# A change to a kernel

A Trainium2 kernel in Tile. Each change is traced through the code before it is run; then its result is given, and at the end why.

## The inputs

From the reference program:

~~~python
D_MODEL = 1024
BATCH = 1
SEQ = 512
DEPTH = 1
CHUNK = 64
MAX_STREAM_CHUNKS = 64
POOL_WINDOWS = (2, 4, 8, 16)
POOL_GROUPS = len(POOL_WINDOWS)
D_POOL = D_MODEL // 2
POOL_GW = D_POOL // POOL_GROUPS
D_CONV = D_MODEL // 2
CONV_WIDTH = 31
N_HEADS = 8
QK_NOPE = 64
QK_ROPE = 32
V_HEAD = 64
Q_LORA = 384
KV_LORA = 256
ROPE_THETA = 10000.0
Q_BLOCK = 128
N_BRANCH = 3
OFF_CONV = D_POOL
OFF_Q = OFF_CONV + 2 * D_CONV
OFF_KV = OFF_Q + Q_LORA
OFF_KR = OFF_KV + KV_LORA
OFF_GATE = OFF_KR + QK_ROPE
D_IN = OFF_GATE + N_BRANCH * D_MODEL
IN_SPLITS = (OFF_CONV, OFF_Q, OFF_KV, OFF_KR, OFF_GATE)
N_EXPERTS = 16
N_GROUPS = 4
EXPERTS_PER_GROUP = N_EXPERTS // N_GROUPS
TOPK_GROUPS = 1
TOP_K = 2
D_EXPERT = 512
MOE_BLOCK = 128
D_PLE = 256
DEEPNORM_ALPHA = (2 * DEPTH) ** 0.25
DEEPNORM_BETA = (8 * DEPTH) ** -0.25
LN_EPS = 1e-5
RMS_EPS = 1e-6
kernel_name = 'hybrid_pool_conv_mla_moe_deepnorm'
~~~

## The kernel

This version passes the check below. Parts that the changes do not touch are left out, as marked.

~~~python
# ... lines 1 to 5 stand in the diff
from concourse import mybir
from concourse._compat import with_exitstack
from concourse.masks import make_identity
F32 = mybir.dt.float32
F32R = mybir.dt.float32r
BF = mybir.dt.bfloat16
I32 = mybir.dt.int32
AF = mybir.ActivationFunctionType
OP = mybir.AluOpType
AX = mybir.AxisListType
PSUM = bass.MemoryType.PSUM
DRAM = bass.MemoryType.DRAM
P = 128
T = 512
D = 1024
KD = D // P
NT = T // P
NH = 8
E = 16
F = 512
CW = 31
ALPHA = 2.0 ** 0.25
LN_EPS = 1e-5
RMS_EPS = 1e-6
OFF_CONV = 512
OFF_Q = 1536
OFF_GATE = 2208
# ... lines 33 to 46 stand in the diff
def trunk_kernel(ctx: ExitStack, tc: tile.TileContext, a, out, dbg=None):
    nc = tc.nc
    dbg = dbg or {}
    def pool(stack, name, side="left", **kw):
        return stack.enter_context(tc.tile_pool(name=name, bufs=1, side=side, reuse_waits="tile", **kw))
    const = pool(ctx, "const")
    small = pool(ctx, "small")
    ring = pool(ctx, "ring")
    psum = pool(ctx, "psum", space=PSUM)
    dram = pool(ctx, "dram", space=DRAM)
    mix, mrg, late, late2 = ExitStack(), ExitStack(), ExitStack(), ExitStack()
    pers = pool(ctx, "pers")
    gen = pool(mix, "gen")
    right = pool(mrg, "right", side="right")
    h_d = dram.tile([T, D], F32, name="h_d")
    h1_d = dram.tile([T, D], F32, name="h1_d")
    mg_d = dram.tile([D, T], F32, name="mg_d")
    th_d = dram.tile([D, T], F32, name="th_d")
    acc_d = dram.tile([T + P, D], F32, name="acc_d")
    def unit(name, shape, dt=F32R):
        return gen.tile([P] + list(shape), dt, name=name, tag="u", bufs=NU)
    def punit(name, shape, dt=F32R):
        return pers.tile([P] + list(shape), dt, name=name, tag="v", bufs=NV)
    def runit(name, shape, dt=F32R):
        return right.tile([P] + list(shape), dt, name=name, tag="r", bufs=NR)
    def wide(name, n=T, dt=F32):
        return gen.tile([P, n], dt, name=name, tag="s", bufs=NS)
    def keep2k(name, n=T, dt=F32):
        return gen.tile([P, n], dt, name=name, tag="zc", bufs=6)
    def tiny(name, n, bufs=3, dt=F32):
        return small.tile([P, n], dt, name=name, bufs=bufs)
    def acc(name):
        return psum.tile([P, 512], F32, name=name, tag="acc", bufs=4)
    def trp(name, dt=F32):
        return psum.tile([P, 512], dt, name=name, tag="tr", bufs=2)
    def rows(v, i0, n):
        return bass.AP(tensor=v.tensor, offset=v.offset + i0 * P, ap=[[P, n], [1, P]])
    def bcast(v, off, n):
        return bass.AP(tensor=v.tensor, offset=v.offset + off, ap=[[0, P], [1, n]])
    def tok(v, tt, n, w):
        return bass.AP(tensor=v.tensor, offset=v.offset + tt * P * w, ap=[[w, P], [1, n]])
    def wsrc(v, off, ld, nk, ncol):
        return bass.AP(tensor=v.tensor, offset=v.offset + off, ap=[[ld, P], [P * ld, nk], [1, ncol]])
    def split(raw, hi, lo, scale=None):
        if scale is None:
            nc.scalar.activation(hi, raw, AF.Copy)
            nc.vector.tensor_tensor(out=lo, in0=raw, in1=hi.bitcast(F32), op=OP.subtract)
        else:
            nc.scalar.activation(hi, raw, AF.Copy, scale=scale)
            nc.vector.scalar_tensor_tensor(out=lo, in0=raw, scalar=scale, in1=hi.bitcast(F32),
                                           op0=OP.mult, op1=OP.subtract)
    def mm3(o, lhs, rhs, first, last):
        nc.tensor.matmul(o, lhs[0], rhs[0], start=first, stop=False)
        nc.tensor.matmul(o, lhs[0], rhs[1], start=False, stop=False)
        nc.tensor.matmul(o, lhs[1], rhs[0], start=False, stop=last)
    ALL = slice(None)
    def pair(hl, *idx):
        return hl[0][idx], hl[1][idx]
    chunks = []
# ... lines 106 to 120 stand in the diff
        nc.sync.dma_start(raw, wsrc(a[name], off, ld, nk, ncol))
        raws.append(raw)
    def emit_chunk():
        i = emitted[0]
        emitted[0] += 1
        key, alloc, gains = chunks[i][0], chunks[i][6], chunks[i][7]
        while len(raws) <= i:
# ... lines 128 to 134 stand in the diff
            for k in range(nk):
                split(raw[:, k, :], hl[0][:, k, :], hl[1][:, k, :], vcol(*gains[k]))
# ... lines 137 to 145 stand in the diff
        return gen.tile([P, D], BF, name="jk", tag="fa", bufs=1)[:, :n]
    def layer_stats(x, n):
        s1 = tiny("s1", 1)
        jk = junk(n)
        nc.scalar.activation(jk, x, AF.Copy, accum_out=s1)
        nm = tiny("nm", 1)
        nc.vector.tensor_scalar(nm, s1, -1.0 / n, None, op0=OP.mult)
        s2 = tiny("s2", 1)
        jk = junk(n)
        nc.scalar.activation(jk, x, AF.Square, bias=nm, accum_out=s2)
        ve = tiny("ve", 1)
        nc.vector.tensor_scalar(ve, s2, 1.0 / n, LN_EPS, op0=OP.mult, op1=OP.add)
        rs = tiny("rs", 1)
        nc.gpsimd.tensor_tensor(out=rs, in0=ve, in1=mhalf[:, :1], op=OP.pow)
        return nm, rs
    def layer_norm(x, g, b, parts=1):
        nm, rs = layer_stats(x, D)
        w = D // parts
        nc.vector.scalar_tensor_tensor(out=x[:, :w], in0=x[:, :w], scalar=nm, in1=g[:, :w], op0=OP.add, op1=OP.mult)
        for i in range(parts):
            c = sl(i, w)
            if i:
                nc.vector.scalar_tensor_tensor(out=x[:, c], in0=x[:, c], scalar=nm, in1=g[:, c],
                                               op0=OP.add, op1=OP.mult)
            nc.vector.scalar_tensor_tensor(out=x[:, c], in0=x[:, c], scalar=rs, in1=b[:, c],
                                           op0=OP.mult, op1=OP.add)
    def load_gb(g, b, alloc):
        r = []
        for n, v in (("lng", g), ("lnb", b)):
            t = alloc(n, [D], F32)
            nc.sync.dma_start(t, bcast(v, 0, D))
            r.append(t)
        return r
# ... lines 179 to 188 left out
    for tt in range(1, NT):
        load_x(tt)
    ident = const.tile([P, P], F32, name="ident")
    make_identity(nc, ident)
    mhalf = const.tile([P, 8], F32, name="mhalf")
# ... lines 194 to 199 left out
    for q in range(4):
        want(("lq", q), "w_in", OFF_Q + 2 * q * P * D_IN, D_IN, 2, 384,
             alloc=lambda nk, nc_: [punit(f"wlq{s}", [nk, nc_]) for s in range(2)])
    for q in range(3):
        want(("lk", q), "w_in", OFF_Q + 384 + 3 * q * P * D_IN, D_IN, min(3, KD - 3 * q), 288,
             alloc=lambda nk, nc_: [runit(f"wlk{s}", [nk, nc_]) for s in range(2)])
# ... lines 206 to 211 left out
    def want_gates(br, proj):
        for m in range(KD):
            want(("gl", br, m), "w_in", OFF_GATE + br * D + P * m, D_IN, KD, P)
            if proj and m % 2 == 0:
                want(("pj", br, m // 2), proj, P * m, D, 4, 256)
    want_qkv(0)
    want(("pw",), "pool_w", 0, P, 4, P)
    want_gates(0, "pool_proj")
    want_qkv(1)
    want_gates(1, None)
# ... lines 222 to 238 stand in the diff
        return hl[0][k // 2][:, k % 2, cols], hl[1][k // 2][:, k % 2, cols]
    def transpose_split(src, tt, hl):
        for q in range(4):
            pp = trp("tp")
            for k in range(2):
                nc.tensor.transpose(pp[:, sl(k)], src[:, sl(2 * q + k)], ident)
            split(pp[:, :256].rearrange("p (k c) -> p k c", k=2), hl[0][q][:, :, sl(tt)], hl[1][q][:, :, sl(tt)])
    hT = new_T("hT", unit)
    for tt in range(NT):
# ... lines 248 to 257 left out
    first = {}
    for key in (("ca", 0), ("cg", 0), ("ca", 1)):
        first[key] = (acc("c0"), take(key))
    for half in range(2):
        for ps, w in first.values():
# ... lines 263 to 268 left out
        nc.sync.dma_start(vr[o:o + n, :], rows(a[name], 0, n))
        vo[name] = o
        o += n
    nvec = o
# ... lines 273 to 288 stand in the diff
    nc.vector.tensor_scalar(dw[:, :, :CW], pd[:, :128].rearrange("p (m c) -> p m c", m=4)[:, :, :CW],
                            0.5, None, op0=OP.mult)
    def vcol(name, i, half=False):
        c = vo[name] + i
        return (vhalf if half else vec)[:, c:c + 1]
    def conv_tile(key):
        if key in first:
            return first[key][0]
        ps = acc("c1")
        w_in_tile(ps, take(key))
        return ps
    for m in range(4):
        pa = conv_tile(("ca", m))
        pg = conv_tile(("cg", m))
        th = wide("th")
        nc.scalar.activation(th, pg, AF.Tanh, scale=0.5)
# ... lines 305 to 321 left out
        for _ in range(n):
            next(tap_it, None)
    def conv_norm():
        nrm = []
        for tt in range(NT):
            pp = trp("cn")
            for m in range(4):
                nc.tensor.transpose(pp[:, sl(m)], cvs[m][:, sl(tt)], ident)
            nm, rs = layer_stats(pp, T)
# ... lines 331 to 335 left out
        hl = [[unit(f"cvh{s}{q}", [2, T]) for q in range(2)] for s in range(2)]
        for m in range(4):
            pp = trp("cb")
            for tt in range(NT):
                nc.tensor.transpose(pp[:, sl(tt)], nrm[tt][:, sl(m)], ident)
            th = wide("th")
            nc.scalar.activation(th, pp, AF.Tanh, scale=vcol("conv_ln_g", m, True), bias=vcol("conv_ln_b", m, True))
            uh = wide("uh")
            nc.scalar.activation(uh, pp, AF.Identity, scale=vcol("conv_ln_g", m, True),
                                 bias=vcol("conv_ln_b", m, True))
# ... lines 346 to 369 stand in the diff
        if lag:
# ... lines 371 to 378 stand in the diff
    nc.vector.tensor_scalar(sin2[:, :, 1, :], cs[:, 1], -1.0, None, op0=OP.mult)
    def rope(o, x, tt, n):
        c = cos2[:, tt:tt + 1]
        s = sin2[:, tt:tt + 1]
# ... lines 383 to 402 stand in the diff
        for k in range(KD):
            mm3(pq[:, :384], kT_of(hT, k, sl(tt)), pair(wlq[k // 2], ALL, k % 2, ALL), k == 0, k == KD - 1)
        for k in range(KD):
            mm3(pk[:, :288], kT_of(hT, k, sl(tt)), pair(wlk[k // 3], ALL, k % 3, ALL), k == 0, k == KD - 1)
        ss = tiny("ss", 2)
# ... lines 408 to 412 left out
        rr = tiny("rr2", 2)
# ... lines 414 to 426 left out
    for tt in range(NT):
# ... lines 428 to 451 left out
        ps = acc("pg")
# ... lines 453 to 455 left out
        ps = acc("pu")
# ... lines 457 to 493 left out
        for tt in range(NT):
# ... lines 495 to 507 left out
        nk = 2 * qp + 2
# ... lines 509 to 514 left out
            ps = psum.tile([P, 512], F32, name="sc", tag="sc", bufs=2)
# ... lines 516 to 535 left out
        po = psum.tile([P, 512], F32, name="po", tag="sc", bufs=2)
# ... lines 537 to 550 left out
        ps = acc("gl")
        w_in_tile(ps, take(("gl", br, m)))
        th = wide("th")
        nc.scalar.activation(th, ps, AF.Tanh, scale=0.5, bias=vcol("b_gate", br * KD + m, True))
        return th
    wp = {}
# ... lines 557 to 559 left out
        py = acc("y")
# ... lines 561 to 572 left out
        th = gate(0, m)
# ... lines 574 to 578 left out
    for m in range(KD):
        th = gate(1, m)
# ... lines 581 to 583 left out
    for m in range(KD):
        th = gate(2, m)
# ... lines 586 to 591 left out
    for m in range(KD):
        th = wide("thc")
        nc.gpsimd.dma_start(th, th_d[sl(m), :])
        project(1, m, lambda s, k: cvh[s][k // 2][:, k % 2, :], th, True)
        hi, lo = kT_of(mT, m, ALL)
        nc.scalar.activation(hi, th, AF.Copy, scale=0.5)
# ... lines 598 to 631 stand in the diff
    nc.gpsimd.memset(tri, 1.0)
    nc.gpsimd.affine_select(out=tri, in_=tri, compare_op=OP.is_gt, fill=0.0, base=0, pattern=[[1, P]],
                            channel_multiplier=-1)
    ones = rt("ones", P, dt=BF)
    nc.gpsimd.memset(ones, 1.0)
    tokid = rt("tokid", NT)
    nc.gpsimd.iota(tokid, pattern=[[P, NT]], base=-T, channel_multiplier=1, allow_small_or_imprecise_dtypes=True)
    slotf = rt("slotf", P)
# ... lines 640 to 655 stand in the diff
            mm3(ps[n, tt], kT_of(mT, 2 * q + k, sl(tt)), pair(w, ALL, k, ALL), q == 0 and k == 0, q == 3 and k == 1)
    def w_out_done(n, tt):
        hr = h1[tt][:, sl(n, 512)]
        nc.vector.scalar_tensor_tensor(out=hr, in0=hr, scalar=ALPHA, in1=ps[n, tt], op0=OP.mult, op1=OP.add)
    for tt in range(NT):
        ps[0, tt] = acc("wo")
    for q in range(4):
# ... lines 663 to 670 stand in the diff
            nc.tensor.transpose(pp[:, sl(tt)], pt[tt // 2][:, tt % 2, sl(k)], ident)
# ... lines 672 to 719 stand in the diff
    s4 = sel.rearrange("p t (g e) -> p (t g) e", e=4)
    pr6 = rt("pr6", NT * 4, 6)
    nc.vector.tensor_tensor(out=pr6[:, :, 0:3], in0=s4[:, :, 0:3], in1=s4[:, :, 1:4], op=OP.add)
    nc.vector.tensor_tensor(out=pr6[:, :, 3:5], in0=s4[:, :, 0:2], in1=s4[:, :, 2:4], op=OP.add)
    nc.vector.tensor_tensor(out=pr6[:, :, 5:6], in0=s4[:, :, 0:1], in1=s4[:, :, 3:4], op=OP.add)
    gs = rt("gs", NT, 4)
    nc.vector.tensor_reduce(out=gs.rearrange("p t g -> p (t g)"), in_=pr6, axis=AX.X, op=OP.max)
    def first_max(v, n, name, o=None):
        mx = rt(name + "m", NT)
        nc.vector.tensor_reduce(out=mx, in_=v, axis=AX.X, op=OP.max)
        if o is None:
            o = rt(name, NT, n)
        nc.vector.tensor_tensor(out=o, in0=v, in1=mx[:, :, None].to_broadcast([P, NT, n]), op=OP.is_equal)
        nc.vector.tensor_tensor(out=o, in0=o, in1=desc[:, None, :n].to_broadcast([P, NT, n]), op=OP.mult)
        nc.vector.tensor_reduce(out=mx, in_=o, axis=AX.X, op=OP.max)
# ... lines 735 to 748 stand in the diff
    first_max(selm, E, "oh0", oh[0])
    selm2 = rt("selm2", NT, E)
    nc.vector.scalar_tensor_tensor(out=selm2, in0=oh[0], scalar=-2e30, in1=selm, op0=OP.mult, op1=OP.add)
    first_max(selm2, E, "oh1", oh[1])
    ohb = rt("ohb", NT, E, dt=BF)
    nc.vector.tensor_tensor(out=ohb, in0=oh[0], in1=oh[1], op=OP.add)
    pps = trp("pos")
    for tt in range(NT):
# ... lines 757 to 762 stand in the diff
        nc.vector.tensor_tensor(out=tmpa, in0=aff, in1=oh[c], op=OP.mult)
        nc.vector.tensor_reduce(out=wts[:, :, c], in_=tmpa, axis=AX.X, op=OP.add)
    wsum = rt("wsum", NT)
    nc.vector.tensor_reduce(out=wsum, in_=wts, axis=AX.X, op=OP.add)
    nc.vector.reciprocal(wsum, wsum)
    nc.vector.tensor_tensor(out=wts, in0=wts, in1=wsum[:, :, None].to_broadcast([P, NT, 2]), op=OP.mult)
    for c in range(2):
        nc.vector.tensor_tensor(out=rv[c][:, :, 0, :], in0=oh[c], in1=tokid[:, :, None].to_broadcast([P, NT, E]),
                                op=OP.mult)
        nc.vector.tensor_tensor(out=rv[c][:, :, 1, :], in0=oh[c], in1=wts[:, :, c:c + 1].to_broadcast([P, NT, E]),
                                op=OP.mult)
    pos = rt("pos", NT, E)
# ... lines 775 to 781 stand in the diff
        nc.vector.tensor_reduce(out=pk_[:, :, c], in_=tmp, axis=AX.X, op=OP.add)
# ... lines 783 to 790 stand in the diff
    sv = rt("sv", 3, E)
    nc.vector.tensor_copy(sv.rearrange("p a e -> p (a e)"), pslot[:, :48])
    sif = rt("sif", E)
    nc.vector.tensor_scalar(sif, sv[:, 2, :], -1.0, 1.0, op0=OP.mult, op1=OP.add)
# ... lines 795 to 800 stand in the diff
    over = rt("over", E)
    nc.vector.tensor_scalar(over, pcn[:, :E], 128.0, None, op0=OP.is_gt)
    for j in (2, 3):
        nc.vector.scalar_tensor_tensor(out=over, in0=pcn[:, :E], scalar=128.0 * j, in1=over, op0=OP.is_gt, op1=OP.add)
    nov = rt("nov", 1)
# ... lines 806 to 820 stand in the diff
            pp = trp("tx")
            for k in range(4):
                nc.tensor.transpose(pp[:, sl(k)], xg[:, sl(4 * q + k)], ident)
            split(pp.rearrange("p (k c) -> p k c", k=4), xe[0][:, sl(q, 4), :], xe[1][:, sl(q, 4), :])
        return xe
    def up_proj(xe, w_up, up, count):
# ... lines 827 to 890 stand in the diff
    def extra_block(i, cum, cume, eid, lane):
        def st(n, *s, dt=F32):
            return moe.tile([P] + list(s), dt, name=n, tag="x" + n, bufs=1)
# ... lines 894 to 906 left out
        pslot = trp("slot")
        for c in range(2):
            for tt in range(NT):
                hit = st("hit", E)
                nc.vector.tensor_tensor(out=hit, in0=oh[c][:, tt, :], in1=es, op=OP.mult)
                rv = st("rvx", 3)
# ... lines 913 to 917 left out
                av = st("av", P)
                nc.vector.tensor_scalar(av, slotf, sp, None, op0=OP.is_equal)
                nc.tensor.matmul(pslot[:, :3], av, rv, start=(c == 0 and tt == 0), stop=(c == 1 and tt == NT - 1))
        sx = st("sx", 3)
# ... lines 922 to 924 left out
        nc.vector.scalar_tensor_tensor(out=sf, in0=sf, scalar=trash, in1=sx[:, 0:1], op0=OP.mult, op1=OP.add)
        si = st("si", 1, dt=I32)
        nc.vector.tensor_scalar(si, sf, float(T), None, op0=OP.add)
        bu = st("bu", 1)
        nc.vector.tensor_scalar(bu, er[:, 0:1], float(D), lane, op0=OP.mult, op1=OP.add)
# ... lines 930 to 939 stand in the diff
            eid = rt("eid", E)
            nc.gpsimd.iota(eid, pattern=[[1, E]], base=0, channel_multiplier=0, allow_small_or_imprecise_dtypes=True)
            lane = rt("lane", 1)
            nc.gpsimd.iota(lane, pattern=[[0, 1]], base=0, channel_multiplier=1, allow_small_or_imprecise_dtypes=True)
            cume = rt("cume", E)
            nc.vector.tensor_copy(cume[:, 0:1], over[:, 0:1])
            for j in range(1, E):
# ... lines 947 to 991 stand in the diff
        nc.scalar.activation(yl[0][:, n, :], dn[n], AF.Copy, scale=wl)
        nc.vector.scalar_tensor_tensor(out=yl[1][:, n, :], in0=dn[n], scalar=wl, in1=yl[0][:, n, :].bitcast(F32),
                                       op0=OP.mult, op1=OP.subtract)
    overflow()
    def final_psum(tt, n):
# ... lines 997 to 1000 left out
        return psum.tile([P, 512], F32, name="fin", tag="sc", bufs=2)
    def final_sum(tt):
        po = [final_psum(tt, n) for n in range(2)]
        s1 = tiny("s1h", 2)
        for n in range(2):
# ... lines 1006 to 1017 stand in the diff
        s2 = tiny("s2h", 2)
        for n in range(2):
            nc.scalar.activation(junk(T), po[n], AF.Square, bias=nm, accum_out=s2[:, n:n + 1])
# ... lines 1021 to 1027 stand in the diff
        ve = tiny("ve", 1)
        nc.vector.tensor_scalar(ve, s2[:, 0:1], s2[:, 1:2], 1.0 / D, op0=OP.add, op1=OP.mult)
        nc.vector.tensor_scalar(ve, ve, LN_EPS, None, op0=OP.add)
        rs = tiny("rs", 1)
        nc.gpsimd.tensor_tensor(out=rs, in0=ve, in1=mhalf[:, :1], op=OP.pow)
# ... lines 1033 to 1039 stand in the diff
    fst = [final_sum(0), final_sum(1)]
    frs = [final_scale(0)]
    for tt in range(1, NT):
        if tt + 1 < NT:
            fst.append(final_sum(tt + 1))
# ... lines 1045 to 1066 left out
~~~

## The check

Each version is built for the chip and then run in the instruction-level simulator with its race detector on. The run must end, and the outputs must be finite and agree with the reference within bounds. A version can fail by a data race, a semaphore race, a deadlock, NaN or inf, wrong values, a read of memory that it has not written, or a refusal by the build. The simulator fills memory that was never written with NaN and refuses most reads of bytes that still belong to an earlier tile. Tile gives a tile its slot at its first write; tiles of one tag take their slots in the order in which the code first writes them, while other ready work may be reordered; a deadlock over slots is found when the kernel is built.

## Change 1, to the kernel above

~~~diff
--- before.py
+++ after.py
@@ -1,5 +1,6 @@
 import itertools
 import math
+from collections import deque
 from contextlib import ExitStack
 import concourse.bass as bass
 import concourse.tile as tile
@@ -33,14 +34,17 @@
 D_IN = 5280
 SCALE = 96 ** -0.5
 NEG = -1e30
-PLO = (0, 256, 512, 768, 1024)
-NU = 12
-NV = 11
+NU = 13
+NV = 10
+NR2 = 0
+NR3 = 4
+NP2 = 3
+NP3 = 2
+LA = 3
+UA = 3
 NR = 8
 NS = 6
-NX = 3
 PLE_AT = (1, 3)
-NR3 = 1
 def sl(i, n=P):
     return slice(i * n, (i + 1) * n)
 @with_exitstack
@@ -106,15 +110,12 @@
     ready = {}
     def want(key, name, off, ld, nk, ncol, alloc=None, gains=None):
         chunks.append((key, name, off, ld, nk, ncol, alloc, gains))
-    def ring_hl(nk, ncol):
-        return [ring.tile([P, nk, ncol], F32R, name=n, tag=n, bufs=3) for n in ("whi", "wlo")]
     raws = []
-    raw_limit = [0]
     emitted = [0]
     def raw_tile(key, shape):
-        if key[0] in ("wo", "pg", "pp"):
-            return punit("raw", shape, F32)
         return gen.tile([P] + shape, F32, name="raw", tag="raw", bufs=3)
+    def next_hl(nk, ncol):
+        return [ring.tile([P, nk, ncol], F32R, name=n, tag=n, bufs=3) for n in ("whi", "wlo")]
     def emit_raw():
         key, name, off, ld, nk, ncol = chunks[len(raws)][:6]
         raw = raw_tile(key, [nk, ncol])
@@ -128,7 +129,7 @@
             emit_raw()
         raw = raws[i]
         nk, ncol = raw.shape[1:]
-        hl = (alloc or ring_hl)(nk, ncol)
+        hl = (alloc or next_hl)(nk, ncol)
         if gains is None:
             split(raw, hl[0], hl[1])
         else:
@@ -137,9 +138,9 @@
         ready[key] = hl
     def take(key, ahead=2):
         i = next(i for i, c in enumerate(chunks) if c[0] == key)
-        while emitted[0] < min(i + 1 + ahead, len(chunks)):
+        while emitted[0] < min(i + 1 + ahead, half_chunks):
             emit_chunk()
-        while len(raws) < min(i + 4, raw_limit[0]):
+        while len(raws) < min(i + 4, half_chunks):
             emit_raw()
         return ready.pop(key)
     def junk(n):
@@ -222,17 +223,30 @@
     want_gates(2, "mla_proj")
     for m in range(0, KD, 2):
         want(("pj", 1, m // 2), "conv_proj", P * m, D, 4, 256)
+    half_chunks = len(chunks)
     for n in range(2):
         for q in range(4):
-            want(("wo", n, q), "w_out", 2 * q * P * D + 512 * n, D, 2, 512,
-                 alloc=(lambda nk, nc_: [res.tile([P, nk, nc_], F32R, name=f"wres{s}", bufs=1) for s in range(2)])
-                 if (n, q) == (1, 3) else None)
-    for q in range(4):
-        if q == 2:
-            raw_limit[0] = len(chunks)
+            want(("wo", n, q), "w_out", 2 * q * P * D + 512 * n, D, 2, 512)
+    def want_ple(q):
         for j in range(2):
-            want(("pg", q, j), "ple_gate", PLO[q] + 4 * j * P * D, D, 4, PLO[q + 1] - PLO[q])
-        want(("pp", q), "ple_proj", PLO[q], D, 2, PLO[q + 1] - PLO[q])
+            want(("pg", q, j), "ple_gate", 256 * q + 4 * j * P * D, D, 4, 256)
+        want(("pp", q), "ple_proj", 256 * q, D, 2, 256)
+    def want_expert(part, e, n):
+        nk = 4 if part == "xu" else 2
+        for q in range(nk):
+            want((part, e, n, q), {"xu": "exp_w_up", "xd": "exp_w_down"}[part],
+                 e * 2 * nk * P * D + 2 * q * P * D + 512 * n, D, 2, 512)
+    want_ple(0)
+    want_ple(1)
+    want_expert("xu", 0, 0)
+    for e in range(E):
+        want_expert("xu", e, 1)
+        if e + 1 < E:
+            want_expert("xu", e + 1, 0)
+        for n in range(2):
+            want_expert("xd", e, n)
+        if e in PLE_AT:
+            want_ple(2 + PLE_AT.index(e))
     def new_T(name, alloc):
         return [[alloc(f"{name}{s}{q}", [2, T]) for q in range(KD // 2)] for s in range(2)]
     def kT_of(hl, k, cols):
@@ -273,16 +287,16 @@
     dwr = gen.tile([32, 512], F32, name="dwr", tag="s", bufs=NS)
     nc.sync.dma_start(dwr[:CW, :], bass.AP(tensor=a["conv_dw"].tensor, offset=a["conv_dw"].offset,
                                               ap=[[512, CW], [1, 512]]))
-    pos_i = small.tile([P, NT], I32, name="pos_i", bufs=1)
+    pos_i = gen.tile([P, NT], I32, name="pos_i", bufs=1)
     nc.sync.dma_start(pos_i, bass.AP(tensor=a["positions"].tensor, offset=a["positions"].offset,
                                        ap=[[1, P], [P, NT]]))
-    vec = const.tile([P, nvec], F32, name="vec")
+    vec = gen.tile([P, nvec], F32, name="vec", bufs=1)
     pv = trp("pv")
     nc.tensor.transpose(pv[:, :nvec], vr[:nvec, :], ident[:nvec, :nvec])
     nc.vector.tensor_copy(vec, pv[:, :nvec])
-    vhalf = const.tile([P, nvec], F32, name="vhalf")
+    vhalf = gen.tile([P, nvec], F32, name="vhalf", bufs=1)
     nc.vector.tensor_scalar(vhalf, vec, 0.5, None, op0=OP.mult)
-    dw = const.tile([P, 4, 32], F32, name="dw")
+    dw = gen.tile([P, 4, 32], F32, name="dw", bufs=1)
     pd = trp("pd")
     for m in range(4):
         nc.tensor.transpose(pd[:, m * 32:m * 32 + CW], dwr[:CW, sl(m)], ident[:CW, :CW])
@@ -346,24 +360,30 @@
             nc.vector.scalar_tensor_tensor(out=uh, in0=th, scalar=1.0, in1=uh, op0=OP.add, op1=OP.mult)
             split(uh, hl[0][m // 2][:, m % 2, :], hl[1][m // 2][:, m % 2, :])
         return hl
-    posf = const.tile([P, NT], F32, name="posf")
+    def zero_acc(zr):
+        nc.gpsimd.memset(zr, 0.0)
+        for i in range(NT + 1):
+            nc.gpsimd.dma_start(acc_d[sl(i), :].rearrange("p (n c) -> p n c", n=2),
+                                zr[:, None, :].to_broadcast([P, 2, 512]))
+    zero_acc(wide("zr"))
+    posf = gen.tile([P, NT], F32, name="posf", bufs=1)
     nc.vector.tensor_copy(posf, pos_i)
-    invf = const.tile([P, 16], F32, name="invf")
+    invf = gen.tile([P, 16], F32, name="invf", bufs=1)
     for j in range(16):
         nc.gpsimd.memset(invf[:, j:j + 1], float(10000.0 ** (-j / 16.0)))
-    ang = const.tile([P, NT, 16], F32, name="ang")
+    ang = gen.tile([P, NT, 16], F32, name="ang", bufs=1)
     for tt in range(NT):
         nc.vector.tensor_scalar(ang[:, tt, :], invf, posf[:, tt:tt + 1], None, op0=OP.mult)
-    cs = const.tile([P, 2, NT, 16], F32, name="cs")
+    cs = gen.tile([P, 2, NT, 16], F32, name="cs", bufs=1)
     c1 = 6.28125
     c2 = 0.0019350051879882812
     c3 = 2.0 * math.pi - c1 - c2
     magic = 12582912.0
     for s, (turn, lag) in enumerate(((0.25, 0.5 * math.pi), (0.0, 0.0))):
-        kk = small.tile([P, NT, 16], F32, name="kk", bufs=2)
+        kk = gen.tile([P, NT, 16], F32, name="kk", bufs=2)
         nc.vector.tensor_scalar(kk, ang, 1.0 / (2.0 * math.pi), turn, op0=OP.mult, op1=OP.add)
         nc.vector.tensor_scalar(kk, kk, magic, magic, op0=OP.add, op1=OP.subtract)
-        rr = small.tile([P, NT, 16], F32, name="rr", bufs=2)
+        rr = gen.tile([P, NT, 16], F32, name="rr", bufs=2)
         nc.vector.scalar_tensor_tensor(out=rr, in0=kk, scalar=-c1, in1=ang, op0=OP.mult, op1=OP.add)
         nc.vector.scalar_tensor_tensor(out=rr, in0=kk, scalar=-c2, in1=rr, op0=OP.mult, op1=OP.add)
         nc.vector.scalar_tensor_tensor(out=rr, in0=kk, scalar=-c3, in1=rr, op0=OP.mult, op1=OP.add)
@@ -371,8 +391,8 @@
             nc.vector.tensor_scalar(rr, rr, lag, None, op0=OP.add)
         nc.vector.tensor_scalar(rr, rr, 3.1415925, -3.1415925, op0=OP.min, op1=OP.max)
         nc.scalar.activation(cs[:, s], rr, AF.Sin)
-    cos2 = const.tile([P, NT, 2, 16], F32, name="cos2")
-    sin2 = const.tile([P, NT, 2, 16], F32, name="sin2")
+    cos2 = gen.tile([P, NT, 2, 16], F32, name="cos2", bufs=1)
+    sin2 = gen.tile([P, NT, 2, 16], F32, name="sin2", bufs=1)
     for j in range(2):
         nc.vector.tensor_copy(cos2[:, :, j, :], cs[:, 0])
     nc.vector.tensor_copy(sin2[:, :, 0, :], cs[:, 1])
@@ -383,20 +403,20 @@
         if n > 1:
             c = c.to_broadcast([P, n, 2, 16])
             s = s.to_broadcast([P, n, 2, 16])
-        ta = small.tile([P, n, 2, 16], F32, name="ropea", tag=f"ropea{n}", bufs=2)
-        tb = small.tile([P, n, 2, 16], F32, name="ropeb", tag=f"ropeb{n}", bufs=2)
+        ta = gen.tile([P, n, 2, 16], F32, name="ropea", tag=f"ropea{n}", bufs=2)
+        tb = gen.tile([P, n, 2, 16], F32, name="ropeb", tag=f"ropeb{n}", bufs=2)
         nc.vector.tensor_tensor(out=ta, in0=x, in1=c, op=OP.mult)
         nc.vector.tensor_tensor(out=tb, in0=x, in1=s, op=OP.mult)
         nc.vector.tensor_tensor(out=o[:, :, 0, :], in0=ta[:, :, 0, :], in1=tb[:, :, 1, :], op=OP.add)
         nc.vector.tensor_tensor(out=o[:, :, 1, :], in0=ta[:, :, 1, :], in1=tb[:, :, 0, :], op=OP.add)
-    rcnt = const.tile([P, 16], F32, name="rcnt")
+    rcnt = gen.tile([P, 16], F32, name="rcnt", bufs=1)
     nc.gpsimd.iota(rcnt, pattern=[[1, 16]], base=1, channel_multiplier=0,
                    allow_small_or_imprecise_dtypes=True)
     nc.vector.reciprocal(rcnt, rcnt)
     wlq = [take(("lq", q)) for q in range(4)]
     wlk = [take(("lk", q)) for q in range(3)]
-    cT = [(unit if k < 4 else punit)(f"cT{k}", [2, T]) for k in range(5)]
-    krot = const.tile([P, NT, 1, 2, 16], F32, name="krot")
+    cT = [unit(f"cT{k}", [2, T]) for k in range(5)]
+    krot = gen.tile([P, NT, 1, 2, 16], F32, name="krot", bufs=1)
     def latents(tt):
         pq = acc("pq")
         pk = acc("pk")
@@ -598,34 +618,63 @@
         nc.vector.scalar_tensor_tensor(out=lo, in0=th, scalar=0.5, in1=hi.bitcast(F32),
                                        op0=OP.mult, op1=OP.subtract)
     mix.close()
+    manual = ExitStack()
+    manual.enter_context(tc.manual_schedule())
+    resid = pool(ctx, "resid")
     moe = pool(ctx, "moe")
     lateA = pool(late, "lateA")
     res = pool(late2, "res")
     def lunit(name, shape, dt=F32R):
         return lateA.tile([P] + list(shape), dt, name=name, bufs=1)
     def wide(name, n=T, dt=F32):
-        return moe.tile([P, n], dt, name=name, tag="s", bufs=4)
+        return moe.tile([P, n], dt, name=name, tag="s", bufs=3)
     def junk(n):
-        return moe.tile([P, D], BF, name="jk", tag="s", bufs=4)[:, :n]
+        return moe.tile([P, D], BF, name="jk", tag="s", bufs=3)[:, :n]
     def rt(n, *s, dt=F32):
         return moe.tile([P] + list(s), dt, name=n, bufs=1)
-    zr = wide("zr")
-    nc.gpsimd.memset(zr, 0.0)
-    for n in range(2):
-        nc.gpsimd.dma_start(acc_d[T:T + P, sl(n, 512)], zr)
-    gb1 = load_gb(a["ln1_g"], a["ln1_b"], lambda n, s_, dt: res.tile([P] + s_, dt, name=n, bufs=1))
-    h1T = new_T("h1T", lunit)
+    raw_slots = deque([(pers, "v", NV)] * NV + [(moe, "mr2", NR2)] * NR2)
+    hl_slots = deque([(ring, ("whi", "wlo"), 3)] * 3 + [(res, ("rhi", "rlo"), NP2)] * NP2)
+    def raw_tile(key, shape):
+        pl, tag, n = raw_slots[0]
+        raw_slots.rotate(-1)
+        return pl.tile([P] + shape, F32, name="raw", tag=tag, bufs=n)
+    def next_hl(nk, ncol):
+        pl, tags, n = hl_slots[0]
+        hl_slots.rotate(-1)
+        return [pl.tile([P, nk, ncol], F32R, name=t, tag=t, bufs=n) for t in tags]
+    def prefetch():
+        while len(raws) < min(emitted[0] + len(raw_slots), len(chunks)):
+            emit_raw()
+    def take(key, ahead=None):
+        i = next(i for i, c in enumerate(chunks) if c[0] == key)
+        while emitted[0] < min(i + 1 + (LA if ahead is None else ahead), len(chunks)):
+            emit_chunk()
+            prefetch()
+        return ready.pop(key)
+    def gather(si, xg):
+        nc.gpsimd.indirect_dma_start(out=xg, out_offset=None, in_=h1_d[:, :],
+                                     in_offset=bass.IndirectOffsetOnAxis(ap=si, axis=0),
+                                     bounds_check=T - 1, oob_is_err=False)
+        return xg
+    first_raws = emitted[0] + 8
+    while len(raws) < first_raws:
+        emit_raw()
     h1 = []
     for tt in range(NT):
-        h1.append(res.tile([P, D], F32, name=f"h1{tt}", bufs=1))
+        h1.append(resid.tile([P, D], F32, name=f"h1{tt}", bufs=1))
         nc.gpsimd.dma_start(h1[tt], h_d[sl(tt), :])
-    pT = [lunit(f"pT{s}", [2, T]) for s in range(2)]
+    gb1 = load_gb(a["ln1_g"], a["ln1_b"], lambda n, s_, dt: res.tile([P] + s_, dt, name=n, bufs=1))
+    rw = rt("rw", KD, E)
+    nc.sync.dma_start(rw, wsrc(a["w_router"], 0, E, KD, E))
     pt = [wide(f"pt{j}").rearrange("p (t c) -> p t c", t=2) for j in range(2)]
     for j in range(2):
         nc.sync.dma_start(pt[j], bass.AP(tensor=a["p"].tensor, offset=a["p"].offset + j * 2 * P * 256,
                                          ap=[[256, P], [P * 256, 2], [1, 256]]))
     rbias = rt("rbias", E)
     nc.sync.dma_start(rbias, bcast(a["router_bias"], 0, E))
+    prefetch()
+    h1T = [lunit(f"h1T{s_}", [KD, T]) for s_ in range(2)]
+    pT = [lunit(f"pT{s_}", [2, T]) for s_ in range(2)]
     desc = rt("desc", E)
     nc.gpsimd.iota(desc, pattern=[[-1, E]], base=E, channel_multiplier=0, allow_small_or_imprecise_dtypes=True)
     tri = rt("tri", P, dt=BF)
@@ -640,16 +689,6 @@
     nc.gpsimd.iota(slotf, pattern=[[1, P]], base=0, channel_multiplier=0, allow_small_or_imprecise_dtypes=True)
     trash = rt("trash", 1)
     nc.gpsimd.iota(trash, pattern=[[0, 1]], base=0, channel_multiplier=1, allow_small_or_imprecise_dtypes=True)
-    rw = rt("rw", KD, E)
-    nc.sync.dma_start(rw, wsrc(a["w_router"], 0, E, KD, E))
-    rwh, rwl = rt("rwh", KD, E, dt=F32R), rt("rwl", KD, E, dt=F32R)
-    split(rw, rwh, rwl)
-    aff = rt("aff", NT, E)
-    def logits(tt):
-        lg = psum.tile([P, 512], F32, name="lg", tag="sc", bufs=2)[:, :E]
-        for k in range(KD):
-            mm3(lg, kT_of(h1T, k, sl(tt)), (rwh[:, k, :], rwl[:, k, :]), k == 0, k == KD - 1)
-        nc.scalar.activation(aff[:, tt, :], lg, AF.Tanh, scale=0.5)
     ps = {}
     def w_out_tiles(n, q, tt, w):
         for k in range(2):
@@ -663,8 +702,8 @@
         w = take(("wo", 0, q))
         for tt in range(NT):
             w_out_tiles(0, q, tt, w)
-    for tt in range(NT):
-        w_out_done(0, tt)
+    rwh, rwl = rt("rwh", KD, E, dt=F32R), rt("rwl", KD, E, dt=F32R)
+    split(rw, rwh, rwl)
     for k in range(2):
         pp = trp("pp")
         for tt in range(NT):
@@ -672,48 +711,93 @@
         nc.scalar.activation(pT[0][:, k, :], pp, AF.Copy, scale=0.5)
         nc.vector.scalar_tensor_tensor(out=pT[1][:, k, :], in0=pp, scalar=0.5, in1=pT[0][:, k, :].bitcast(F32),
                                        op0=OP.mult, op1=OP.subtract)
+    for tt in range(NT):
+        w_out_done(0, tt)
     w2 = [take(("wo", 1, q), 3 - q) for q in range(4)]
-    def norm1(tt):
-        ps[1, tt] = acc("wo")
-        for q in range(4):
-            w_out_tiles(1, q, tt, w2[q])
+    plg = psum.tile([P, 512], F32, name="lg", tag="sc", bufs=2)[:, :NT * E]
+    aff = rt("aff", NT, E)
+    stats = {}
+    def norm_sums(tt):
         w_out_done(1, tt)
-        layer_norm(h1[tt], *gb1)
+        s1 = tiny("s1", 1)
+        nc.scalar.activation(junk(D), h1[tt], AF.Copy, accum_out=s1)
+        nm = tiny("nm", 1)
+        nc.vector.tensor_scalar(nm, s1, -1.0 / D, None, op0=OP.mult)
+        s2 = tiny("s2", 1)
+        nc.scalar.activation(junk(D), h1[tt], AF.Square, bias=nm, accum_out=s2)
+        nc.vector.scalar_tensor_tensor(out=h1[tt], in0=h1[tt], scalar=nm, in1=gb1[0], op0=OP.add, op1=OP.mult)
+        ve = tiny("ve", 1)
+        nc.vector.tensor_scalar(ve, s2, 1.0 / D, LN_EPS, op0=OP.mult, op1=OP.add)
+        rs = tiny("rs", 1)
+        nc.gpsimd.tensor_tensor(out=rs, in0=ve, in1=mhalf[:, :1], op=OP.pow)
+        nc.vector.scalar_tensor_tensor(out=h1[tt], in0=h1[tt], scalar=rs, in1=gb1[1], op0=OP.mult, op1=OP.add)
         nc.gpsimd.dma_start(h1_d[sl(tt), :], h1[tt])
         dump("h1", tt, h1[tt])
-    norm1(0)
-    for tt in range(1, NT):
-        norm1(tt)
-        transpose_split(h1[tt - 1], tt - 1, h1T)
-        logits(tt - 1)
-    transpose_split(h1[3], 3, h1T)
+    def h1_T(tt):
+        for q in range(2):
+            pp = trp("tp")
+            for k in range(4):
+                nc.tensor.transpose(pp[:, sl(k)], h1[tt][:, sl(4 * q + k)], ident)
+            split(pp.rearrange("p (k c) -> p k c", k=4), h1T[0][:, sl(q, 4), sl(tt)], h1T[1][:, sl(q, 4), sl(tt)])
+    def logits(tt):
+        for k in range(KD):
+            mm3(plg[:, sl(tt, E)], (h1T[0][:, k, sl(tt)], h1T[1][:, k, sl(tt)]), (rwh[:, k, :], rwl[:, k, :]),
+                k == 0, k == KD - 1)
+    pw_ = {}
+    def ple_weights(q):
+        for j in range(2):
+            pw_[q, j] = take(("pg", q, j), 1 - j)
+        pw_[q, 2] = take(("pp", q), 0)
+    def ple_mm(q, tt):
+        pg = acc("plg")[:, :256]
+        for k in range(KD):
+            mm3(pg, (h1T[0][:, k, sl(tt)], h1T[1][:, k, sl(tt)]), pair(pw_[q, k // 4], ALL, k % 4, ALL),
+                k == 0, k == KD - 1)
+        pe = acc("pe")[:, :256]
+        for k in range(2):
+            mm3(pe, (pT[0][:, k, sl(tt)], pT[1][:, k, sl(tt)]), pair(pw_[q, 2], ALL, k, ALL), k == 0, k == 1)
+        th = moe.tile([P, 256], F32, name="eth", bufs=3)
+        nc.scalar.activation(th, pg, AF.Tanh, scale=0.5)
+        return q, tt, th, pe
+    def ple_add(q, tt, th, pe):
+        nc.vector.scalar_tensor_tensor(out=th, in0=th, scalar=1.0, in1=pe, op0=OP.add, op1=OP.mult)
+        hr = h1[tt][:, sl(q, 256)]
+        nc.vector.scalar_tensor_tensor(out=hr, in0=hr, scalar=ALPHA, in1=th, op0=OP.mult, op1=OP.add)
+    def w_out_row(tt, qs):
+        for q in qs:
+            if q == 0:
+                ps[1, tt] = acc("wo")
+            w_out_tiles(1, q, tt, w2[q])
+    w_out_row(0, range(4))
+    norm_sums(0)
+    w_out_row(1, range(4))
+    norm_sums(1)
+    w_out_row(2, range(2))
+    h1_T(0)
+    w_out_row(2, range(2, 4))
+    norm_sums(2)
+    logits(0)
+    w_out_row(3, range(2))
+    h1_T(1)
+    w_out_row(3, range(2, 4))
+    norm_sums(3)
     mrg.close()
+    logits(1)
+    ple_weights(0)
+    e0 = ple_mm(0, 0)
+    h1_T(2)
+    ple_add(*e0)
+    e0 = ple_mm(0, 1)
+    h1_T(3)
+    logits(2)
+    ple_add(*e0)
+    e0 = ple_mm(0, 2)
+    ple_weights(1)
     logits(3)
-    ples = []
-    def ple_store():
-        for tt, q, th in ples:
-            nc.gpsimd.dma_start(acc_d[sl(tt), PLO[q]:PLO[q + 1]], th, accum_op=OP.add)
-        ples.clear()
-    def ple(q):
-        n = PLO[q + 1] - PLO[q]
-        w = [take(("pg", q, j), 0) for j in range(2)]
-        wp = take(("pp", q), 0)
-        for tt in range(NT):
-            ps = acc("plg")[:, :n]
-            for k in range(KD):
-                mm3(ps, kT_of(h1T, k, sl(tt)), pair(w[k // 4], ALL, k % 4, ALL), k == 0, k == KD - 1)
-            th = wide("th", n)
-            nc.scalar.activation(th, ps, AF.Tanh, scale=0.5)
-            pe = psum.tile([P, 512], F32, name="pe", tag="sc", bufs=2)[:, :n]
-            for k in range(2):
-                mm3(pe, (pT[0][:, k, sl(tt)], pT[1][:, k, sl(tt)]), pair(wp, ALL, k, ALL), k == 0, k == 1)
-            nc.vector.scalar_tensor_tensor(out=th, in0=th, scalar=1.0, in1=pe, op0=OP.add, op1=OP.mult)
-            ples.append((tt, q, th))
-    for tt in range(NT):
-        nc.scalar.activation(h1[tt], h1[tt], AF.Copy, scale=ALPHA)
-        nc.gpsimd.dma_start(acc_d[sl(tt), :], h1[tt])
-    late2.close()
-    moer = pool(ctx, "moer", side="right")
+    nc.scalar.activation(aff.rearrange("p t e -> p (t e)"), plg, AF.Tanh, scale=0.5)
+    ple_add(*e0)
+    e3 = ple_mm(0, 3)
+    f0 = ple_mm(1, 0)
     nc.vector.tensor_scalar(aff, aff, 1.0, 0.5, op0=OP.add, op1=OP.mult)
     sel = rt("sel", NT, E)
     nc.vector.tensor_tensor(out=sel, in0=aff, in1=rbias[:, None, :].to_broadcast([P, NT, E]), op=OP.add)
@@ -735,14 +819,14 @@
         nc.vector.tensor_tensor(out=o, in0=desc[:, None, :n].to_broadcast([P, NT, n]),
                                 in1=mx[:, :, None].to_broadcast([P, NT, n]), op=OP.is_equal)
         return o
-    keep = first_max(gs, 4, "keep")
+    kept = first_max(gs, 4, "keep")
     selm = rt("selm", NT, E)
     sm4 = selm.rearrange("p t (g e) -> p (t g) e", e=4)
     def per_expert(v):
         return v.rearrange("p t g -> p (t g)")[:, :, None].to_broadcast([P, NT * 4, 4])
-    nc.vector.tensor_tensor(out=sm4, in0=s4, in1=per_expert(keep), op=OP.mult)
+    nc.vector.tensor_tensor(out=sm4, in0=s4, in1=per_expert(kept), op=OP.mult)
     off = rt("off", NT, 4)
-    nc.vector.tensor_scalar(off, keep, 1.0, 1e30, op0=OP.subtract, op1=OP.mult)
+    nc.vector.tensor_scalar(off, kept, 1.0, 1e30, op0=OP.subtract, op1=OP.mult)
     nc.vector.tensor_tensor(out=sm4, in0=sm4, in1=per_expert(off), op=OP.add)
     rv = [rt(f"rv{c}", NT, 3, E) for c in range(2)]
     oh = [rv[c][:, :, 2, :] for c in range(2)]
@@ -757,6 +841,7 @@
         o = pps[:, sl(tt, E)]
         for t2 in range(tt + 1):
             nc.tensor.matmul(o, tri if t2 == tt else ones, ohb[:, t2, :], start=t2 == 0, stop=t2 == tt)
+    f1 = ple_mm(1, 1)
     wts = rt("wts", NT, 2)
     tmpa = rt("tmpa", NT, E)
     for c in range(2):
@@ -775,7 +860,6 @@
     nc.vector.tensor_copy(pos.rearrange("p t e -> p (t e)"), pps[:, :NT * E])
     pk_ = rt("pk", NT, 2)
     tmp = rt("tmpw", NT, E)
-    pslot = trp("slot")
     avs = []
     for c in range(2):
         nc.vector.tensor_tensor(out=tmp, in0=pos, in1=oh[c], op=OP.mult)
@@ -783,8 +867,14 @@
         av = wide("av").rearrange("p (t s) -> p t s", t=NT)
         nc.vector.tensor_tensor(out=av, in0=slotf[:, None, :].to_broadcast([P, NT, P]),
                                 in1=pk_[:, :, c:c + 1].to_broadcast([P, NT, P]), op=OP.is_equal)
+        avs.append(av)
+    ple_add(*e3)
+    ple_add(*f0)
+    f2 = ple_mm(1, 2)
+    pslot = trp("slot")
+    for c in range(2):
         for tt in range(NT):
-            nc.tensor.matmul(pslot[:, :48], av[:, tt, :], rv[c][:, tt].rearrange("p a e -> p (a e)"),
+            nc.tensor.matmul(pslot[:, :48], avs[c][:, tt, :], rv[c][:, tt].rearrange("p a e -> p (a e)"),
                              start=(c == 0 and tt == 0), stop=(c == 1 and tt == NT - 1))
     gidx = rt("gidx", E, dt=I32)
     nc.vector.tensor_scalar(gidx, pslot[:, :E], float(T), None, op0=OP.add)
@@ -795,6 +885,11 @@
     nc.vector.scalar_tensor_tensor(out=sif, in0=sif, scalar=trash, in1=sv[:, 0, :], op0=OP.mult, op1=OP.add)
     sidx = rt("sidx", E, dt=I32)
     nc.vector.tensor_scalar(sidx, sif, float(T), None, op0=OP.add)
+    xg = moe.tile([P, D], F32, name="xg", bufs=1)
+    nc.gpsimd.memset(xg, 0.0)
+    gather(gidx[:, 0:1], xg)
+    ple_add(*f1)
+    f3 = ple_mm(1, 3)
     pcn = trp("cnt")
     for tt in range(NT):
         nc.tensor.matmul(pcn[:, :E], ones, ohb[:, tt, :], start=tt == 0, stop=tt == NT - 1)
@@ -806,15 +901,8 @@
     nc.vector.tensor_reduce(out=nov, in_=over, axis=AX.X, op=OP.add)
     novi = rt("novi", 1, dt=I32)
     nc.vector.tensor_copy(novi, nov)
-    xgs = [moer.tile([P, D], F32, name=f"xg{i}", bufs=1) for i in range(2)]
-    for x in xgs:
-        nc.gpsimd.memset(x, 0.0)
-    xg_next = itertools.cycle(xgs)
-    def gather(si, xg):
-        nc.gpsimd.indirect_dma_start(out=xg, out_offset=None, in_=h1_d[:, :],
-                                     in_offset=bass.IndirectOffsetOnAxis(ap=si, axis=0),
-                                     bounds_check=T - 1, oob_is_err=False)
-        return xg
+    ple_add(*f2)
+    ple_add(*f3)
     def flip(xg):
         xe = [moer.tile([P, KD, P], F32R, name=f"xe{s}", bufs=2) for s in range(2)]
         for q in range(2):
@@ -827,64 +915,43 @@
         for _ in range(count):
             k, n, w = next(w_up)
             mm3(up[n], pair(xe, ALL, k, ALL), w, k == 0, k == KD - 1)
-    def up_start(e, xe):
-        up = [acc("up") for _ in range(2)]
-        w_up = stream(a["exp_w_up"], e * D * D, KD)
-        up_proj(xe, w_up, up, KD)
-        return up, w_up, xe
     def glu(up):
         s = wide("s")
         nc.scalar.activation(s, up[0], AF.Silu)
         nc.vector.tensor_tensor(out=s, in0=s, in1=up[1], op=OP.mult)
         return s
-    def down_proj(s, w_dn):
+    def act_T(s):
         pp = trp("ta")
         for k in range(4):
             nc.tensor.transpose(pp[:, sl(k)], s[:, sl(k)], ident)
         ae = [moer.tile([P, 4, P], F32R, name=f"ae{s_}", bufs=1) for s_ in range(2)]
         split(pp.rearrange("p (k c) -> p k c", k=4), ae[0], ae[1])
+        return ae
+    def down_proj(ae, w_dn):
         dn = [psum.tile([P, 512], F32, name="dn", tag="sc", bufs=2) for _ in range(2)]
         for k, n, w in w_dn:
             mm3(dn[n], pair(ae, ALL, k, ALL), w, k == 0, k == 3)
         return dn
     def scatter(dn, wt, si):
-        yb = moer.tile([P, D], F32, name="yb", bufs=2)
+        yb = moer.tile([P, D], F32, name="yb", bufs=1)
         for n in range(2):
             nc.scalar.activation(yb[:, sl(n, 512)], dn[n], AF.Copy, scale=wt)
         nc.gpsimd.indirect_dma_start(out=acc_d[:, :], out_offset=bass.IndirectOffsetOnAxis(ap=si, axis=0),
                                      in_=yb, in_offset=None, compute_op=OP.add)
-    counth = [0]
-    raw_slots = [(pers, "v", NV), (moe, "mr2", 2), (moer, "mr3", 1)]
-    raw_turn = []
-    def mraw_tile(shape):
-        if not raw_turn:
-            raw_turn.extend(r for r in raw_slots for _ in range(r[2]))
-        pl, tag, n = raw_turn.pop(0)
-        return pl.tile([P] + shape, F32, name="mraw", tag=tag, bufs=n)
-    def moe_hl():
-        i = counth[0] % (3 + NX)
-        counth[0] += 1
-        if i < 3:
-            return ring_hl(2, 512)
-        return [moer.tile([P, 2, 512], F32R, name=n, bufs=NX) for n in ("xhi", "xlo")]
-    def stream(v, off, nk):
-        for n in range(2):
-            for q in range(nk // 2):
-                raw = mraw_tile([2, 512])
-                nc.sync.dma_start(raw, wsrc(v, off + 2 * q * P * D + 512 * n, D, 2, 512))
-                hl = moe_hl()
-                split(raw, hl[0], hl[1])
-                for k in range(2):
-                    yield 2 * q + k, n, pair(hl, ALL, k, ALL)
+    def stream(key, n, first, last, ahead=None):
+        for q in range(first, last):
+            w = take(key + (n, q), ahead)
+            for k in range(2):
+                yield 2 * q + k, n, pair(w, ALL, k, ALL)
     def row_stream(v, base, nk):
         for k in range(nk):
-            raw = mraw_tile([2, 512])
+            raw = raw_tile(None, [2, 512])
             ix = small.tile([P, 1], I32, name="ix", bufs=4)
             nc.vector.tensor_scalar(ix, base, float(k * P), None, op0=OP.add)
             nc.gpsimd.indirect_dma_start(out=raw.rearrange("p n c -> p (n c)"), out_offset=None,
                                          in_=v.rearrange("l e k n -> (l e k) n"),
                                          in_offset=bass.IndirectOffsetOnAxis(ap=ix, axis=0))
-            hl = moe_hl()
+            hl = next_hl(2, 512)
             split(raw, hl[0], hl[1])
             for n in range(2):
                 yield k, n, pair(hl, ALL, n, ALL)
@@ -930,10 +997,10 @@
         bd = st("bd", 1)
         nc.vector.tensor_scalar(bd, er[:, 0:1], float(F), lane, op0=OP.mult, op1=OP.add)
         up = [acc("up") for _ in range(2)]
-        xg = mraw_tile([D])
+        xg = raw_tile(None, [D])
         nc.gpsimd.memset(xg, 0.0)
         up_proj(flip(gather(si, xg)), row_stream(a["exp_w_up"], bu, KD), up, 2 * KD)
-        scatter(down_proj(glu(up), row_stream(a["exp_w_down"], bd, 4)), sx[:, 1:2], si)
+        scatter(down_proj(act_T(glu(up)), row_stream(a["exp_w_down"], bd, 4)), sx[:, 1:2], si)
     def overflow():
         n_extra = nc.values_load(novi[0:1, 0:1], min_val=0, max_val=7)
         with tc.If(n_extra > 0):
@@ -947,45 +1014,59 @@
                 nc.vector.tensor_tensor(out=cume[:, j:j + 1], in0=cume[:, j - 1:j], in1=over[:, j:j + 1], op=OP.add)
             cum = rt("cum", E)
             nc.vector.tensor_tensor(out=cum, in0=cume, in1=over, op=OP.subtract)
+            zero_acc(wide("zr"))
             for i in range(7):
                 extra_block(i, cum, cume, eid, lane)
             final_loads()
     def final_loads():
         for tt in range(NT):
-            nc.sync.dma_start(fin[tt], acc_d[sl(tt), :])
-    xg = [gather(gidx[:, e:e + 1], next(xg_next)) for e in range(2)]
-    ple(0)
-    ple(1)
-    ple_store()
-    cur = up_start(0, flip(xg[0]))
+            nc.gpsimd.dma_start(h1[tt], acc_d[sl(tt), :], accum_op=OP.add)
+    late2.close()
+    for i in range(NP2):
+        hl_slots.remove((res, ("rhi", "rlo"), NP2))
+    moer = pool(ctx, "moer", side="right")
+    hl_slots.extendleft([(moer, ("xhi", "xlo"), NP3)] * NP3)
+    raw_slots.extendleft([(moer, "mr3", NR3)] * NR3)
+    def up_part(e, n, first, last):
+        if (n, first) == (0, 0):
+            ups[e] = [acc("up") for _ in range(2)]
+        up_proj(xes[e], stream(("xu", e), n, first, last), ups[e], 2 * (last - first))
+    ups, xes = {}, {}
+    xes[0] = flip(xg)
+    gather(gidx[:, 1:2], xg)
+    up_part(0, 0, 0, 4)
     for e in range(E):
-        up, w_up, xe = cur
+        more = e + 1 < E
+        if more:
+            xes[e + 1] = flip(xg)
         if e + 2 < E:
-            xg.append(gather(gidx[:, e + 2:e + 3], next(xg_next)))
-        if e + 1 < E:
-            xe2 = flip(xg[e + 1])
-        up_proj(xe, w_up, up, KD)
-        s = glu(up)
-        if e + 1 < E:
-            cur = up_start(e + 1, xe2)
-        dn = down_proj(s, stream(a["exp_w_down"], e * F * D, 4))
-        if e + 1 < E:
+            gather(gidx[:, e + 2:e + 3], xg)
+        up_part(e, 1, 0, 4)
+        s = glu(ups[e])
+        if more:
+            up_part(e + 1, 0, 0, UA)
+        ae = act_T(s)
+        if more:
+            up_part(e + 1, 0, UA, 4)
+        dn = down_proj(ae, itertools.chain(stream(("xd", e), 0, 0, 2), stream(("xd", e), 1, 0, 2)))
+        if more:
             scatter(dn, sv[:, 1, e:e + 1], sidx[:, e:e + 1])
         if e in PLE_AT:
-            ple(2 + PLE_AT.index(e))
-            ple_store()
+            q = 2 + PLE_AT.index(e)
+            ple_weights(q)
+            for tt in range(NT):
+                ple_add(*ple_mm(q, tt))
         if e == PLE_AT[1]:
             late.close()
             lateB = pool(ctx, "lateB")
-            raw_slots.append((lateB, "mr4", NR3))
             toks = wide("toks")
             nc.gpsimd.iota(toks, pattern=[[1, T]], base=-T, channel_multiplier=0,
                            allow_small_or_imprecise_dtypes=True)
             last_hit = lateB.tile([P, T], F32R, name="last_hit", bufs=1)
             nc.vector.tensor_scalar(last_hit, toks, sv[:, 0, E - 1:E], None, op0=OP.is_equal)
             gb2 = load_gb(a["ln2_g"], a["ln2_b"], lambda n, s_, dt: lateB.tile([P] + s_, dt, name=n, bufs=1))
+    manual.close()
     wl = sv[:, 1, E - 1:E]
-    fin = [lateB.tile([P, D], F32, name=f"fin{tt}", bufs=1) for tt in range(NT)]
     final_loads()
     yl = [lateB.tile([P, 2, 512], F32R, name=f"yl{s_}", bufs=1) for s_ in range(2)]
     for n in range(2):
@@ -1006,12 +1087,12 @@
             for s_ in range(2):
                 nc.tensor.matmul(po[n], last_hit[:, sl(tt)], yl[s_][:, n, :], start=s_ == 0, stop=tt == 0 and s_ == 1)
             if tt == 0:
-                hr = fin[tt][:, sl(n, 512)]
+                hr = h1[tt][:, sl(n, 512)]
                 nc.vector.scalar_tensor_tensor(out=hr, in0=po[n], scalar=1.0, in1=hr, op0=OP.mult, op1=OP.add,
                                                accum_out=s1[:, n:n + 1])
                 po[n] = hr
             else:
-                nc.tensor.matmul(po[n], ident, fin[tt][:, sl(n, 512)], start=False, stop=True)
+                nc.tensor.matmul(po[n], ident, h1[tt][:, sl(n, 512)], start=False, stop=True)
                 nc.scalar.activation(junk(T), po[n], AF.Copy, accum_out=s1[:, n:n + 1])
         nm = tiny("nm", 1)
         nc.vector.tensor_scalar(nm, s1[:, 0:1], s1[:, 1:2], -1.0 / D, op0=OP.add, op1=OP.mult)
@@ -1021,7 +1102,7 @@
         return po, nm, s2
     def final_scale(tt):
         po, nm, s2 = fst[tt]
-        r = fin[tt]
+        r = h1[tt]
         for n in range(2):
             nc.vector.scalar_tensor_tensor(out=r[:, sl(n, 512)], in0=po[n], scalar=nm, in1=gb2[0][:, sl(n, 512)],
                                            op0=OP.add, op1=OP.mult)
@@ -1033,7 +1114,7 @@
         return rs
     def final_store(tt, rs):
         for n in range(2):
-            hr = fin[tt][:, sl(n, 512)]
+            hr = h1[tt][:, sl(n, 512)]
             nc.vector.scalar_tensor_tensor(out=hr, in0=hr, scalar=rs, in1=gb2[1][:, sl(n, 512)],
                                            op0=OP.mult, op1=OP.add)
             nc.sync.dma_start(out[sl(tt), sl(n, 512)], hr)
~~~

### Trace

1. Hunks, in order.
- Constants: NU 12→13, NV 11→10, NR3 1→4, new NR2=0, NP2=3, NP3=2, LA=3, UA=3.
- `raw_tile`, `next_hl`, `take`: the first half stops at `half_chunks`.
- The chunk list gains all expert weights, keys `("xu"/"xd", e, n, q)`.
- Small tiles move from `const`/`small` to `gen`; `cT[4]` moves to tag "u".
- `zero_acc` zeroes all of `acc_d` on the GpSimd queue.
- After `mix.close()`: `manual_schedule`, pool `resid`, tag "s" 4→3 slots, rotating `raw_slots` and `hl_slots`, `prefetch`.
- `plg` in tag "sc", `norm_sums`, `h1_T`, and `ple_mm`/`ple_add` on tags "acc" and "eth", accumulating into `h1`.
- Routing is interleaved with ple; one `xg`; `yb` 2→1.
- `overflow` zeroes `acc_d` again; `final_loads` becomes an accumulating DMA into `h1`; `fin` is removed.

2. Do the moved tiles outlive `gen`? `vec`, `vhalf`, `cos2`, `krot` and `rcnt` are read in printed lines only before `mix.close()`. No late chunk passes `gains`, so `vcol` is not called later. `ident` and `mhalf` stay in `const`. `gen` gains one 4 KiB unit plus a few KiB from other pools, and `pers` loses 4 KiB. The unit uses that decide whether NV=10 and NU=13 suffice are left out.

3. `zero_acc`. It writes 5 blocks of 128 rows, 640 = T+P. The destination names each element once, and the step-0 dim is on the source. The Trainium skill, "DMA: Bandwidth & Descriptors", permits a repeating source and puts accumulating DMAs on GpSimd, which is where `final_loads` now issues them.

4. Raw slots. Late chunk indices: wo 0–7, ple0 8–10, ple1 11–13, xu(0,0) 14–17.
- Raw j takes slot j mod 10, and `prefetch` bounds raws by `emitted+10`, so raw j is traced after split j−10.
- After `extendleft` the deque holds 14 entries and rotation keeps its cyclic order. A tag's n-th later tile is therefore one full turn away, and its predecessor's split is already traced.

5. hl slots, order ring, ring, ring, res, res, res. Does a split take a slot whose readers are traced later?
- Chunks 0–2 ring, 3–5 res, 6–7 ring. `take(wo,0,q)` emits up to q+3: chunk 6 at q=3 reuses chunk 0, already consumed. Chunk 7 at `take(wo,1,0)` with ahead 3 reuses chunk 1.
- `w2` = chunks 4, 5 (res), 6, 7 (ring).
- `ple_weights(0)` follows `w_out_row(3, …)`: 8 ring (after 2), 9 res (after 3), 10 res (after 4).
- `ple_weights(1)`: 11 res (after 5), 12 ring (after 6), 13 ring (after 7). Chunks 8–10 stay live for `ple_mm(0, 3)`, and none is displaced.
- Chunk 14 is emitted only at `up_part(0,0,0,4)`, after all of ple 0 and 1.
- Then 5 slots: xhi, xhi, ring, ring, ring. `take(i)` emits i+3, reusing chunk i−2, whose matmuls the lazy `stream` has already traced.
- At ple q=2, index p: the last xd take emitted up to p+2, and all three ple takes emit nothing. The next take, p+3, emits p+3..p+6; p+5 and p+6 reuse p and p+1 after the four `ple_mm` calls.
- The take order equals the want order: xu(e,1), xu(e+1,0), xd(e,0), xd(e,1), ple.

6. Tag "acc", 4 slots. Each `ple_mm` takes two; `pg` is freed by its Tanh, `pe` by `ple_add`. Take ring order with slots a, b, c, d.
- ps[1,0..3] sit on a–d. e0(0,0) takes a, b; (0,1) takes c, d; (0,2) takes a, b. Each predecessor's last read is traced earlier.
- `e3`: pg c, pe d (held). `f0`: pg a, pe b (held).
- `f1 = ple_mm(1, 1)` comes before `ple_add(*e3)`. Its pg takes c, which is free. Its pe would take d under a strict ring and wait for `ple_add(*e3)`.
- Is that a cycle? `ple_add(*e3)` is traced on VectorE after the `pos` copy, which needs the `pps` matmuls, traced before `f1` on TensorE. No VectorE instruction between them reads f1's results. The wait is a stall only.
- `f2` follows the adds of e3 and f0, and `f3` follows `ple_add(*f1)`. Live `pe` tiles never exceed three, and `f3`'s pe on d follows f1's add.

7. Tag "eth", 3 slots. e3, f0 and f1 are live together, which is three. f2's Tanh reuses e3's slot after its add; f3's reuses f0's.

8. Tag "sc" and `plg`. `logits(tt)` writes columns 16tt..16tt+15 with `start` at k=0. The Trainium skill, "PSUM — Partial Sum Buffer", says a start clears the bank's bits but not its data. Each group finishes its 24 matmuls before the next begins, so earlier columns survive until the single Tanh after `logits(3)`. Nothing else takes "sc" meanwhile.

9. Tag "tr", 2 slots: `pps` is copied before `pslot`; `pcn` reuses the slot of `pps`. `pslot` is read by `gidx` and `sv` before `flip` needs its slot. Tag "s", 3 slots: two `av` tiles, with junk tiles dying at once. `toks` is read at once.

10. Values. `norm_sums` traces the Square read of `h1[tt]` before the in-place update, a tracked write after read. The `h1_d` store and `h1_T(tt)` are traced before the first `ple_add` on that tt: h1_T(2) before the add of (0,2), h1_T(3) before e3's add. Each 256-column quarter gets `ALPHA*h + th` once: q=0, 1 early, q=2, 3 at e=1, 3. Gathers read the unscaled `h1_d`.

11. Single `xg`. `flip` for e+1 is traced before the gather of e+2. At e=0, gather 1 is traced before `flip`. `xe` has 2 slots: xes[e+1] replaces xes[e−1], finished in trip e−1. `ups[e]` and `ups[e+1]` use exactly four banks, and at ple time `ups[e]` has been freed by `glu`, leaving two for pg and pe.

12. End. `final_loads()` adds the scatters of experts 0–14 into `h1`. Inside the `If`, `zero_acc` clears `acc_d` after those reads, and the second load adds only the extras. Expert 15 goes through `last_hit`. `raw_tile` inside the `If` has 14 slots, all free.

13. Space per partition, late phase in KiB. Before `mrg.close()`: pers 40, ring 24, right 32, resid 16, lateA 32+4, res 24+8, moe about 6+3+4+9, total about 202 plus `small` and `const`, against about 208. Part of `moe` is written only after `right` closes. Later: pers 40, ring 24, resid 16, lateA 36, moe about 22, moer 16+16+16+4+4=56, total about 194. Left-out tiles prevent a byte sum.

14. Weighing. No certain fault appears in the printed lines. The riskiest new access is the accumulating DMA into `h1` beside `zero_acc` inside `overflow`; it is closed by `final_loads()` being traced before `overflow()` on the same tracked tiles `h1` and `acc_d`. The remaining risks are SBUF space near the limit, then a slot deadlock in left-out first-half code. The forecast is a pass.

Verdict before the run: it passes the check (chance of passing: 62 in 100).

### Result

The version passed the check.

## Why change 1 passed

A near version deadlocked:

~~~text
DeadlockException: Deadlock detected!
Tile av_5201 (needed by I-5202, InstTensorTensor from kernel.py::868) is waiting for a slot of tag 's' of pool 'moe' (bufs=4); all of that tag's slots are held by av_5197, th_5057, th_5091, th_5175.
Tile pe_5232 (needed by I-5233, InstMatmult from kernel.py::103) is waiting for a slot of tag 'acc' of pool 'psum' (bufs=4); all of that tag's slots are held by pe_5050, pe_5084, pe_5168, plg_5207.
If the tiles on a line above must be live at the same time, raise bufs= for their tag or give some of them another tag.
  line 1144, in kernel: with tile.TileContext(nc) as tc:
~~~

From that version to this one:

~~~diff
--- before.py
+++ after.py
@@ -628,7 +628,7 @@
         return lateA.tile([P] + list(shape), dt, name=name, bufs=1)
     def wide(name, n=T, dt=F32):
-        return moe.tile([P, n], dt, name=name, tag="s", bufs=4)
+        return moe.tile([P, n], dt, name=name, tag="s", bufs=3)
     def junk(n):
-        return moe.tile([P, D], BF, name="jk", tag="s", bufs=4)[:, :n]
+        return moe.tile([P, D], BF, name="jk", tag="s", bufs=3)[:, :n]
     def rt(n, *s, dt=F32):
         return moe.tile([P] + list(s), dt, name=n, bufs=1)
@@ -757,5 +757,5 @@
         for k in range(2):
             mm3(pe, (pT[0][:, k, sl(tt)], pT[1][:, k, sl(tt)]), pair(pw_[q, 2], ALL, k, ALL), k == 0, k == 1)
-        th = wide("th", 256)
+        th = moe.tile([P, 256], F32, name="eth", bufs=3)
         nc.scalar.activation(th, pg, AF.Tanh, scale=0.5)
         return q, tt, th, pe
~~~

The tightest place is the interleaving of ple with routing. `ple_mm` returns `th` and `pe`, and both stay live until the matching `ple_add`. When the `av` loop runs, `e3`, `f0` and `f1` are all pending, because `ple_add(*e3)` is written after the loop.

The rule comes from the message: a tag needs as many slots as it has tiles that must be live at the same time. In the near version `th = wide("th", 256)` put the three pending `th` tiles in tag "s" with two `av` tiles: five tiles for bufs=4. `av_5201` waited for a slot held by `av_5197`, `th_5057`, `th_5091` and `th_5175`. Under `manual_schedule`, which keeps each engine in written order, the code releases these only through work written later: the `ple_add` calls on the same VectorE stream and the `pslot` matmuls.

The second line likely follows from the first. `pe_5232` is likely the `pe` of `f2`, waiting behind three `pe` tiles whose adds never issue. Such a build yields no program.

The line that keeps it right is `th = moe.tile([P, 256], F32, name="eth", bufs=3)`. Three pending `th` tiles fill its three slots exactly, and `f2` writes its `th` only after `ple_add(*e3)`. Tag "s" then holds just the two `av` tiles in three slots.

The trace in hindsight. Steps 7 and 9 decided it: three pending `th` in three "eth" slots, two `av` in tag "s". Step 6 rests on a false premise, the strict ring, at "Its pe would take d under a strict ring and wait for `ple_add(*e3)`": with only `e3` and `f0` holding a `pe`, two "acc" slots remain for `f1`, and the message shows three `pe` plus `plg_5207` holding slots together. Its clearing, "a stall only", therefore tested the wrong wait; had the slot been strict, `ple_add(*e3)` does not depend on `f1`, so the outcome stands. Steps 2 and 13 rested on left-out lines. Step 13 also miscounts `lateA`: the two `pT` tiles of shape `[2, T]` take 4 KiB each, so it holds 32+8 KiB, and the totals are about 206 and 198, not 202 and 194. The pass settles SBUF space, NU and NV, and simulator ordering under `manual_schedule` on the path that the run took, but nothing about the chip.

To carry over. When a change separates a tile's producer from its last reader and places other work between them, count per tag the tiles live at the widest point, including unrelated tiles sharing the tag through a helper like `wide`, and compare with bufs.
